# A change to a kernel

A Trainium2 kernel in Tile. Each change is traced through the code before it is run; then its result is given, and at the end why.

## The inputs

From the reference program:

~~~python
D_MODEL = 1024
BATCH = 1
SEQ = 512
DEPTH = 2
N_MIXERS = 2
N_A_LAYERS = (DEPTH + 1) // 2
N_B_LAYERS = DEPTH // 2
DIL_CONFIGS = ((128, 1), (512, 4), (2048, 16))
N_GROUPS = len(DIL_CONFIGS)
A_HEADS = 8
A_HEAD_DIM = 128
A_WIDTH = A_HEADS * A_HEAD_DIM
A_QKV_COLS = 3 * N_GROUPS * A_WIDTH
B_HEADS = 8
Q_LORA = 256
KV_LORA = 128
NOPE_DIM = 128
ROPE_DIM = 64
V_DIM = 128
QK_DIM = NOPE_DIM + ROPE_DIM
B_IN_COLS = Q_LORA + KV_LORA + ROPE_DIM
D_FF = 4 * D_MODEL
ROPE_THETA = 10000.0
EPS = 1e-6
Q_BLOCK = 128
NEG_FILL = -1e30
DEPTH_2 = 1
D_MIX = D_MODEL
D_ATTN = D_MIX // 2
D_LRU = D_MIX - D_ATTN
HEAD_DIM = 64
V_DIM_2 = 2 * HEAD_DIM
N_ATTN_HEADS = D_ATTN // V_DIM_2
N_LRU_BLOCKS = 8
LRU_BLOCK = D_LRU // N_LRU_BLOCKS
CONV_WIDTH = 4
CONV_PAD = (CONV_WIDTH // 2, CONV_WIDTH - 1 - CONV_WIDTH // 2)
LRU_C = 8.0
MIX_IN = 3 * D_ATTN + 2 * D_LRU
D_FF_2 = ((8 * D_MODEL // 3 + 127) // 128) * 128
N_SUB = 3
_first_inputs = second_inputs
def setup_inputs(seed=0):
    out = dict(first_inputs(seed))
    for name, value in second_inputs(seed + 1).items():
        if name != "x":
            out[name + "_2"] = value
    return out
def setup_inputs(seed=0):
    import zlib
    import numpy as np
    out = dict(_drawn_inputs(seed))
    spreads = {}
    factors = {'norm_mix': 3.663,
     'a_q_gain': 8.0,
     'a_k_gain': 8.0,
     'b_q_a_gain': 8.0,
     'b_kv_a_gain': 4.324,
     'b_q_gain': 8.0,
     'b_k_gain': 8.0,
     'b_ada_2': 4.08,
     'norm_g_2': 4.033,
     'lru_lambda_2': 25.167,
     'conv_w_2': 5.209,
     'conv_b_2': 8.0,
     'lru_w_gate_2': 5.924,
     'lru_b_gate_2': 8.0}
    for name, (base, spread) in spreads.items():
        noise = np.random.default_rng([zlib.crc32(name.encode()), seed]).standard_normal(out[name].shape)
        drawn = base * np.exp(spread * noise) if base else spread * noise
        out[name] = __import__('jax').numpy.asarray(drawn.astype(out[name].dtype))
    for name, factor in factors.items():
        out[name] = (out[name] * factor).astype(out[name].dtype)
    return out
~~~

## The kernel

This version passes the check below. Parts that the changes do not touch are left out, as marked.

~~~python
import math
import numpy as np
import concourse.bass as bass
import concourse.tile as tile
from concourse import mybir
from concourse.masks import make_identity
F32 = mybir.dt.float32
F32R = mybir.dt.float32r
I32 = mybir.dt.int32
AF = mybir.ActivationFunctionType
ALU = mybir.AluOpType
AX = mybir.AxisListType
DRAM = bass.MemoryType.DRAM
PSUM = bass.MemoryType.PSUM
P = 128
S = 512
NB = S // P
D = 1024
KD = D // P
EPS = 1e-6
NEG = -1e30
D_FF = 4096
D_FF2 = 2816
def constants():
    f4 = np.float32
    p = np.arange(P)
    blk = np.arange(NB)
    nat = blk[:, None] * P + p[None, :]
    kv0 = (nat + 64) % S
    g1 = 4 * p[None, :] + blk[:, None]
    def table(order, d):
        freqs = f4(10000.0) ** (-np.arange(0, d, 2, dtype=f4) / f4(d))
        ang = order.astype(f4)[..., None] * freqs.astype(f4)
        c, s = np.cos(ang), np.sin(ang)
        both = np.stack([np.concatenate([c, c], -1), np.concatenate([-s, s], -1)], 0)
        return np.ascontiguousarray(both.transpose(0, 2, 1, 3)).astype(f4)
    rope_a = np.stack([table(o, 128) for o in (nat, kv0, g1)], 0)
    rope_b = table(nat, 64)
    m0 = [np.where(np.abs(nat[b][:, None] - kv0[c % NB][None]) <= 64, 0.0, NEG)
          for b, c in ((0, -1), (0, 0), (1, 0), (1, 1), (3, 2), (3, 3))]
    m1 = np.where(np.abs(p[:, None] - p[None]) <= 64, 0.0, NEG)
    m2 = np.where(p[:, None] % 4 == p[None] % 4, 0.0, NEG)
    masks = np.concatenate(m0 + [m1, m2], 1).astype(f4)
    inv = (10000.0 ** (-np.arange(0, 64, 2, dtype=np.float64) / 64)).astype(f4)
    return {"k_rope_a": rope_a, "k_rope_b": rope_b, "k_masks": masks, "k_inv": inv}
def drain(gen):
    for _ in gen:
        pass
def chain(*gens):
    for g in gens:
        yield from g
class Ahead:
    def __init__(self, thunks):
        self.rest = iter(thunks)
        self.ready = next(self.rest)()
    def __call__(self):
        got, more = self.ready, next(self.rest, None)
        self.ready = more and more()
        return got
def weave(main, *sides):
    for _ in main:
        for s in sides:
            next(s, None)
class Net:
    def __init__(self, ctx, tc, a):
# ... lines 66 to 69 left out
        self.const = ent(tc.tile_pool(name="const", bufs=1))
        self.wp = ent(tc.tile_pool(name="wp", bufs=5))
        self.nrm = ent(tc.tile_pool(name="nrm", bufs=1))
        self.ps = ent(tc.tile_pool(name="ps", bufs=4, space=PSUM))
        self.dram = ent(tc.tile_pool(name="scr", bufs=1, space=DRAM))
        c = self.const
        self.ident = c.tile([P, P], F32, name="ident")
        make_identity(nc, self.ident)
        self.ones = c.tile([P, P], F32R, name="ones")
        nc.gpsimd.tensor_scalar(out=self.ones, in0=self.ident, scalar1=0.0, scalar2=1.0, op0=ALU.mult, op1=ALU.add)
        self.mhalf = c.tile([P, 16], F32, name="mhalf")
        nc.gpsimd.memset(self.mhalf, -0.5)
        self.x = c.tile([P, NB, D], F32, name="x_sb")
        self.hTh = c.tile([P, KD, S + 64], F32R, name="hTh")
        self.hTl = c.tile([P, KD, S + 64], F32R, name="hTl")
        self.lru = None
        self.late = []
    def weight(self, src, eng=None):
        nc = self.nc
        _, m, n = src.shape
        sz = m * n
        raw = self.wp.tile([P, 1024], F32, name="w_raw", tag="w_raw", bufs=3)
        r = raw[:, :sz].rearrange("p (a b) -> p a b", a=m)
        nc.sync.dma_start(out=r, in_=src)
        hi = self.wp.tile([P, 1024], F32R, name="w_hi", tag="w_hi")
        lo = self.wp.tile([P, 1024], F32R, name="w_lo", tag="w_lo")
        nc.scalar.copy(out=hi[:, :sz], in_=raw[:, :sz])
        (eng or nc.vector).tensor_tensor(out=lo[:, :sz], in0=raw[:, :sz], in1=hi[:, :sz].bitcast(F32), op=ALU.subtract)
        v = lambda t: t[:, :sz].rearrange("p (a b) -> p a b", a=m)
        return v(hi), v(lo)
    def cols(self, w, c0, n=256, eng=None):
        kt = w.shape[0] // P
        step = 1024 // n
        r = w.rearrange("(k p) n -> p k n", p=P)
        return [(k, self.weight(r[:, k:min(k + step, kt), c0:c0 + n], eng)) for k in range(0, kt, step)]
    def mm3(self, ps, lh, ll, rh, rl, start, stop):
        mm = self.nc.tensor.matmul
        mm(ps, lh, rl, start=start, stop=False)
        mm(ps, ll, rh, start=False, stop=False)
        mm(ps, lh, rh, start=False, stop=stop)
    def psum(self, tag, bufs):
        return self.ps.tile([P, 512], F32, name="ps_" + tag, tag=tag, bufs=bufs)
    def bank(self):
        return self.psum("mm", 4)
    def tbank(self):
        return self.psum("tr", 2)
    def abank(self):
        return self.psum("at", 2)
    def split(self, hi, lo, src):
        self.nc.scalar.copy(out=hi, in_=src)
        self.nc.vector.tensor_tensor(out=lo, in0=src, in1=hi.bitcast(F32), op=ALU.subtract)
    def linear_T(self, ps, tiles, c, n=P, hT=None, t0=0, tn=S):
        hh, hl = hT or (self.hTh, self.hTl)
        last = tiles[-1][0] + tiles[-1][1][0].shape[1] - 1
        for k0, (wh, wl) in tiles:
            for kk in range(wh.shape[1]):
                k = k0 + kk
                self.mm3(ps, wh[:, kk, c:c + n], wl[:, kk, c:c + n], hh[:, k, t0:t0 + tn], hl[:, k, t0:t0 + tn],
                         k == 0, k == last)
    def linear_N(self, ps, tiles, tok, c, n, hT=None):
        hh, hl = hT or (self.hTh, self.hTl)
        last = tiles[-1][0] + tiles[-1][1][0].shape[1] - 1
        for k0, (wh, wl) in tiles:
            for kk in range(wh.shape[1]):
                k = k0 + kk
                self.mm3(ps, tok(hh, k), tok(hl, k), wh[:, kk, c:c + n], wl[:, kk, c:c + n], k == 0, k == last)
    def halves(self, parts):
        banks = [self.bank() for _ in parts]
        for t0 in (0, S // 2):
            for ps, (wt, c) in zip(banks, parts):
                self.linear_T(ps[:, t0:t0 + S // 2], wt, c, t0=t0, tn=S // 2)
        return banks
    def bcast(self, row, name, bufs=2, pool=None, n=D):
        t = (pool or self.nrm).tile([P, n], F32, name=name, tag=name, bufs=bufs)
        self.nc.sync.dma_start(out=t, in_=row.partition_broadcast(P))
        return t
    def rpow(self, out, ms, eps=EPS):
        n = ms.shape[1]
        self.nc.gpsimd.tensor_scalar(out=ms, in0=ms, scalar1=eps, scalar2=None, op0=ALU.add)
        self.nc.gpsimd.tensor_tensor(out=out, in0=ms, in1=self.mhalf[:, :n], op=ALU.pow)
    def squares(self, ms, hf, src):
        self.nc.scalar.activation(out=self.junk(), in_=src, func=AF.Square, scale=1.0 / 32.0, accum_out=ms[:, hf:hf + 1])
    def row_rstd(self, ms):
        rs = self.nrm.tile([P, 1], F32, name="rs", tag="rs", bufs=4)
        self.nc.gpsimd.tensor_scalar(out=rs, in0=ms[:, 0:1], scalar1=ms[:, 1:2], scalar2=EPS, op0=ALU.add, op1=ALU.add)
        self.nc.gpsimd.tensor_tensor(out=rs, in0=rs, in1=self.mhalf[:, 0:1], op=ALU.pow)
        return rs
    def pair(self):
        return self.nrm.tile([P, 2], F32, name="ms", tag="ms", bufs=3 * NB)
    def norm_to_hT(self, gain, shift=None):
        nc = self.nc
        mss = [self.pair() for _ in range(NB)]
        def half(b, hf):
# ... lines 163 to 167 left out
            h = self.nrm.tile([P, D], F32, name="h_nrm", tag="h_nrm", bufs=2)
# ... lines 169 to 178 left out
    def flush(self, keep=0):
        while len(self.late) > keep:
            self.late.pop(0)()
    def to_T(self, h, b, j):
        nc = self.nc
        t = self.abank() if j else self.tbank()
        for q in range(4):
            nc.tensor.transpose(t[:, q * P:(q + 1) * P], h[:, (4 * j + q) * P:(4 * j + q + 1) * P], self.ident)
        v = t.rearrange("p (k t) -> p k t", k=4)
        ks, ts = slice(4 * j, 4 * j + 4), slice(b * P, (b + 1) * P)
        self.split(self.hTh[:, ks, ts], self.hTl[:, ks, ts], v)
    def ffn_relu(self, pool, w1, w2, fill):
        nc = self.nc
        nch = D_FF // 512
        def up(c):
            ah = pool.tile([P, 4, 512], F32R, name="ah", tag="ah")
            al = pool.tile([P, 4, 512], F32R, name="al", tag="al")
# ... lines 196 to 199 left out
            for j, wt in enumerate(wts):
                for m in range(2):
# ... lines 202 to 206 left out
                    r = pool.tile([P, 512], F32, name="r", tag="r", bufs=2)
                    a2 = pool.tile([P, 512], F32, name="a2", tag="a2", bufs=2)
# ... lines 209 to 212 left out
        def down(c, hid):
            wt = self.rows(w2, c * 4, 4)
            for _ in self.accumulate(hid, wt, self.add_x):
                next(fill, None)
        def last(hids):
            for _ in self.finish(w2, hids, lambda ps, b, hf: self.add_x(ps, b, hf, True)):
                next(fill, None)
        self.chunked(nch, up, down, last)
    def rows(self, w, k0, n):
        r = w.rearrange("(k p) n -> p k n", p=P)
        return [(k, self.weight(r[:, k0 + k:k0 + k + 1, :])) for k in range(n)]
    def accumulate(self, hid, wt, sink):
        ah, al = hid
        tok = lambda b: (lambda t, k: t[:, k, b * P:(b + 1) * P])
        for b in range(NB):
            for hf in range(2):
                ps = self.bank()
                self.linear_N(ps, wt, tok(b), hf * 512, 512, (ah, al))
                sink(ps, b, hf)
                yield
    def add_x(self, ps, b, hf, last=False):
        xs = self.x[:, b, hf * 512:(hf + 1) * 512]
        self.nc.vector.tensor_tensor(out=xs, in0=ps, in1=xs, op=ALU.add)
        if last:
            self.done(b, hf)
    def chunked(self, nch, up, down, last):
        prev = up(0)
        for c in range(1, nch):
            hid = up(c)
            if c < nch - 1:
                down(c - 1, prev)
                prev = hid
        last((prev, hid))
    def finish(self, w, hids, sink):
        r = w.rearrange("(k p) n -> p k n", p=P)
        n = 4 * len(hids)
        k0 = w.shape[0] // P - n
        for hf in range(2):
            cs = slice(hf * 512, (hf + 1) * 512)
            wt = [self.weight(r[:, k0 + k:k0 + k + 2, cs]) for k in range(0, n, 2)]
            for b in range(NB):
                ps = self.bank()
                bs = slice(b * P, (b + 1) * P)
                for k in range(n):
                    (ah, al), (wh, wl) = hids[k // 4], wt[k // 2]
                    self.mm3(ps, ah[:, k % 4, bs], al[:, k % 4, bs], wh[:, k % 2, :], wl[:, k % 2, :],
                             k == 0, k == n - 1)
                sink(ps, b, hf)
                yield
    def mixer_a(self, pool):
        nc, a = self.nc, self.a
        tabs = self.dram.tile([3, 2, 2, P, NB, P], F32, name="tab_a")
        masks = pool.tile([P, 1024], F32, name="masks", tag="masks", bufs=1)
        mask0 = [masks[:, 0:512], None, masks[:, 256:768]]
        mask12 = [None, masks[:, 768:896], masks[:, 896:1024]]
        w = a["a_w_qkv"][0]
        wo = a["a_w_o"][0].rearrange("(k p) n -> p k n", p=P)
        nat = lambda t, k, b: t[:, k, b * P:(b + 1) * P]
        shifted = lambda t, k, b: t[:, k, 64 + b * P:64 + (b + 1) * P]
        strided = lambda t, k, b: t[:, k, b:S:4]
        toks = [(nat, shifted, shifted), (strided,) * 3, (strided,) * 3]
        st_dram = self.dram.tile([4, 2, 4, S], F32, name="st_a")
        f_dram = self.dram.tile([4, 4, NB, P], F32, name="f_a")
        def table(qd, g, wh, cs, gb):
            t = pool.tile([P, NB, P], F32, name="tab", tag="tab", bufs=6)
            if qd:
                nc.sync.dma_start(out=t, in_=tabs[g, wh, cs])
                return t
            nc.sync.dma_start(out=t, in_=a["k_rope_a"][(wh, 2, 2)[g], cs])
            nc.gpsimd.tensor_tensor(out=t, in0=t, in1=gb[:, cs:cs + 1, :].to_broadcast([P, NB, P]), op=ALU.mult)
            nc.gpsimd.dma_start(out=tabs[g, wh, cs], in_=t)
            return t
        def tables(qd, g):
            tab = {}
            for wh in range(2):
                gb = None
                if qd == 0:
                    gain = a["a_q_gain" if wh == 0 else "a_k_gain"][0, g]
                    gb = pool.tile([P, 2, P], F32, name="gb", tag="pr", bufs=4)
                    nc.sync.dma_start(out=gb[:, 0, :], in_=gain.partition_broadcast(P))
                    nc.sync.dma_start(out=gb[:, 1, 0:64], in_=gain[64:128].partition_broadcast(P))
                    nc.sync.dma_start(out=gb[:, 1, 64:128], in_=gain[0:64].partition_broadcast(P))
                for cs in range(2):
                    tab[wh, cs] = table(qd, g, wh, cs, gb)
            return tab
        def rotate(u, wh, bp, ps, tab):
            heads = ps.rearrange("p (n d) -> p n d", d=P)
            ss = pool.tile([P, 4], F32, name="ss", tag="ss", bufs=4)
            t1 = pool.tile([P, 512], F32, name="t1", tag="t1", bufs=4)
            t2 = pool.tile([P, 512], F32, name="t2", tag="t2", bufs=1)
            sc = 1.0 if wh == 0 else 1.0 / math.sqrt(128.0)
            for n in range(4):
                nc.scalar.activation(out=t2[:, n * P:(n + 1) * P], in_=heads[:, n, :], func=AF.Square, scale=sc,
                                     accum_out=ss[:, n:n + 1])
            if wh == 0:
                self.rpow(u["rq"][:, 4 * bp:4 * bp + 4], ss, EPS * P)
                y = ps
            else:
                rk = pool.tile([P, 4], F32, name="rk", tag="rk", bufs=2)
                self.rpow(rk, ss)
                y = pool.tile([P, 512], F32, name="yk", tag="yk", bufs=1)
                for n in range(4):
                    nc.scalar.activation(out=y[:, n * P:(n + 1) * P], in_=heads[:, n, :], func=AF.Copy,
                                         scale=rk[:, n:n + 1])
            cb = tab[wh, 0][:, 2 * bp:2 * bp + 2, :].unsqueeze(2).to_broadcast([P, 2, 2, P])
            sb = tab[wh, 1][:, 2 * bp:2 * bp + 2, :].rearrange("p b (e i) -> p b e i", e=2)
            sb = sb.unsqueeze(2).to_broadcast([P, 2, 2, 2, 64])
            v4 = lambda t: t.rearrange("p (b h d) -> p b h d", b=2, h=2)
            v5 = lambda t: t.rearrange("p (b h e i) -> p b h e i", b=2, h=2, e=2)
            nc.vector.tensor_tensor(out=v4(t1), in0=v4(y), in1=cb, op=ALU.mult)
            nc.vector.tensor_tensor(out=v5(t2), in0=v5(y)[:, :, :, ::-1, :], in1=sb, op=ALU.mult)
            nc.vector.tensor_tensor(out=t1, in0=t1, in1=t2, op=ALU.add)
            return t1
        def turn(u, dst, pre):
            for h in range(2):
                t = self.tbank()
                for b in range(NB):
                    n = (b % 2) * 2 + h
                    nc.tensor.transpose(t[:, b * P:(b + 1) * P], pre[b // 2][:, n * P:(n + 1) * P], self.ident)
                o = pool.tile([P, S], F32, name=dst, tag=dst, bufs=3)
                nc.scalar.copy(out=o, in_=t)
                u[dst][h] = o
        def project(qd, g, u):
            wt = self.cols(w, g * D + qd * 256, eng=nc.gpsimd if (qd, g) == (0, 1) else None)
            tab = tables(qd, g)
            u["rq"] = pool.tile([P, 8], F32, name="rq", tag="rq", bufs=3)
            pre = {}
            for wh in range(3):
                if wh:
                    wt = self.cols(w, (wh * 3 + g) * D + qd * 256)
                if wh == 2:
                    u["v"] = pool.tile([P, NB, 256], F32, name="v", tag="v", bufs=2)
                for bp in range(2):
                    ps = self.bank()
                    for i in range(2):
                        b = 2 * bp + i
                        self.linear_N(ps[:, i * 256:(i + 1) * 256], wt, lambda t, k: toks[g][wh](t, k, b), 0, 256)
                        if i == 0:
                            yield
                    if wh == 2:
                        nc.scalar.copy(out=u["v"][:, 2 * bp:2 * bp + 2, :], in_=ps.rearrange("p (b n) -> p b n", b=2))
                    else:
                        pre[wh, bp] = rotate(u, wh, bp, ps, tab)
                    if wh == 1 and bp == 1:
                        turn(u, "qT", (pre[0, 0], pre[0, 1]))
                    yield
            u["kpre"] = (pre[1, 0], pre[1, 1])
        def softmax(u, g, h, s0, st):
            kpb = 1 if g else 2
            bpb = 4 // kpb
            nb, den = st[:, 0, h], st[:, 1, h]
            v = lambda t: t.rearrange("p (b k) -> p b k", b=bpb)
            qT, kT, rq = u["qT"][h], u["kT"][h], u["rq"].rearrange("p (b h) -> p h b", h=2)[:, h]
            sc = self.abank()
            for i in range(bpb):
                b = s0 + i
                lhs = qT[:, b * P:(b + 1) * P]
                if g or b:
                    k0 = (b if g else b - 1) * P
                    nc.tensor.matmul(sc[:, i * kpb * P:(i + 1) * kpb * P], lhs, kT[:, k0:k0 + kpb * P],
                                     start=True, stop=True)
                else:
                    nc.tensor.matmul(sc[:, 0:P], lhs, kT[:, 384:512], start=True, stop=True)
                    nc.tensor.matmul(sc[:, P:256], lhs, kT[:, 0:P], start=True, stop=True)
            pr = pool.tile([P, 512], F32, name="pr", tag="pr", bufs=4)
            mx = pool.tile([P, NB], F32, name="mx", tag="mx", bufs=4)
            mk = mask12[g].unsqueeze(1).to_broadcast([P, NB, P]) if g else v(mask0[s0])
            nc.vector.tensor_tensor(out=v(pr), in0=v(sc), in1=mk, op=ALU.add)
            bs = slice(s0, s0 + bpb)
            nc.vector.tensor_reduce(out=mx[:, bs], in_=v(pr), axis=AX.X, op=ALU.max, negate=True)
            nc.vector.tensor_tensor(out=nb[:, bs], in0=mx[:, bs], in1=rq[:, bs], op=ALU.mult)
            for i in range(bpb):
                b = s0 + i
                nc.scalar.activation(out=v(pr)[:, i, :], in_=v(pr)[:, i, :], func=AF.Exp, bias=nb[:, b:b + 1],
                                     scale=rq[:, b:b + 1], accum_out=den[:, b:b + 1])
            return pr
        def flip(pr):
            t = self.tbank()
            for n in range(4):
                nc.tensor.transpose(t[:, n * P:(n + 1) * P], pr[:, n * P:(n + 1) * P], self.ident)
            pt = pool.tile([P, 512], F32, name="pt", tag="pt", bufs=2)
            nc.scalar.copy(out=pt, in_=t)
            return pt
        def values(u, g, h, pts):
            kpb = 1 if g else 2
            pv = self.abank()
            for b in range(NB):
                for i in range(kpb):
                    n = b * kpb + i
                    nc.tensor.matmul(pv[:, b * P:(b + 1) * P],
                                     u["v"][:, (b if g else (b - 1 + i) % NB), h * P:(h + 1) * P],
                                     pts[n // 4][:, (n % 4) * P:(n % 4 + 1) * P], start=i == 0, stop=i == kpb - 1)
            return pv
        def attend_strided(qd, g, u, og):
            turn(u, "kT", u["kpre"])
            yield
            st = pool.tile([P, 2, 2, NB], F32, name="st", tag="st", bufs=3)
            prs = []
            for h in range(2):
                prs.append(softmax(u, g, h, 0, st))
                yield
            nc.sync.dma_start(out=st_dram[qd, g - 1].rearrange("n (p b) -> p n b", b=NB),
                              in_=st.rearrange("p s h b -> p (s h) b"))
            pts = []
            for h in range(2):
                pts.append(flip(prs[h]))
                yield
                yield
            for h in range(2):
                pv = values(u, g, h, [pts[h]])
                o = pool.tile([P, S], F32, name="og", tag="og", bufs=4)
                nc.scalar.copy(out=o.rearrange("p (m r) -> p r m", r=4), in_=pv.rearrange("p (r m) -> p r m", r=4))
                og[g, h] = o
                yield
                yield
        def attend_local(qd, u, og):
            turn(u, "kT", u["kpre"])
            s = pool.tile([P, 2, 2, 8], F32, name="cs", tag="cs", bufs=1)
            nc.sync.dma_start(out=s.rearrange("p g s n -> p (g s n)"),
                              in_=st_dram[qd].rearrange("g n (b p) -> p (g n b)", p=P))
            yield
            st = pool.tile([P, 2, 2, NB], F32, name="st", tag="st", bufs=3)
            prs = []
            for h in range(2):
                for s0 in (0, 2):
                    prs.append(softmax(u, 0, h, s0, st))
                    yield
            own = st.rearrange("p s h b -> p s (h b)")
            T = lambda n, name: pool.tile([P, n, 8], F32, name=name, tag=name, bufs=1)
            lo, e, dn = T(1, "clo"), T(3, "ce"), T(3, "cd")
            tt = nc.vector.tensor_tensor
            tt(out=lo[:, 0], in0=s[:, 0, 0], in1=s[:, 1, 0], op=ALU.min)
            tt(out=lo[:, 0], in0=lo[:, 0], in1=own[:, 0], op=ALU.min)
            tt(out=e[:, 0:2], in0=lo.to_broadcast([P, 2, 8]), in1=s[:, :, 0], op=ALU.subtract)
            tt(out=e[:, 2], in0=lo[:, 0], in1=own[:, 0], op=ALU.subtract)
            nc.scalar.activation(out=e, in_=e, func=AF.Exp)
            tt(out=dn[:, 0:2], in0=e[:, 0:2], in1=s[:, :, 1], op=ALU.mult)
            tt(out=dn[:, 2], in0=e[:, 2], in1=own[:, 1], op=ALU.mult)
            tt(out=lo[:, 0], in0=dn[:, 0], in1=dn[:, 1], op=ALU.add)
            tt(out=lo[:, 0], in0=lo[:, 0], in1=dn[:, 2], op=ALU.add)
            nc.vector.reciprocal(out=lo, in_=lo)
            tt(out=e, in0=e, in1=lo.to_broadcast([P, 3, 8]), op=ALU.mult)
            t = self.tbank()
            nc.tensor.transpose(t[0:16, 0:P], e[:, 0:2].rearrange("p g n -> p (g n)"), self.ident)
            row = pool.tile([16, P], F32, name="crow", tag="crow", bufs=1)
            nc.scalar.copy(out=row, in_=t[0:16, 0:P])
            nc.sync.dma_start(out=f_dram[qd].rearrange("n b p -> (n b) p"), in_=row)
            fs = {}
            for h in range(2):
                for g in (1, 2):
                    f = pool.tile([P, S], F32, name="f", tag="f", bufs=3)
                    nc.sync.dma_start(out=f, in_=f_dram[qd, (g - 1) * 2 + h].rearrange("b p -> (b p)").partition_broadcast(P))
                    fs[g, h] = f
            yield
            for h in range(2):
                pts = []
                for n in range(2):
                    pr = prs[2 * h + n]
                    for i in range(2):
                        b = 2 * n + i
                        nc.vector.tensor_scalar(out=pr[:, i * 256:(i + 1) * 256], in0=pr[:, i * 256:(i + 1) * 256],
                                                scalar1=e[:, 2, h * NB + b:h * NB + b + 1], scalar2=None, op0=ALU.mult)
                    pts.append(flip(pr))
                    yield
                pv = values(u, 0, h, pts)
                for g in (1, 2):
                    tt(out=og[g, h], in0=og[g, h], in1=fs[g, h], op=ALU.mult)
                    tt(out=og[g, h], in0=og[1, h] if g == 2 else pv, in1=og[g, h], op=ALU.add)
                oh = pool.tile([P, S], F32R, name="oh", tag="oh", bufs=2)
                ol = pool.tile([P, S], F32R, name="ol", tag="ol", bufs=2)
                self.split(oh, ol, og[2, h])
                u["o", h] = (oh, ol)
                yield
        side, post = iter(()), iter(())
        for qd in range(4):
            og = {}
            for g in (1, 2, 0):
                u = {"qT": [None, None], "kT": [None, None]}
                for _ in project(qd, g, u):
                    next(post, None)
                    next(side, None)
                if g == 1 and qd == 0:
                    nc.sync.dma_start(out=masks, in_=a["k_masks"])
                    for t in (self.hTh, self.hTl):
                        nc.scalar.copy(out=t[:, :, S:S + 64], in_=t[:, :, 0:64].bitcast(F32))
                drain(side)
                drain(post)
                if g:
                    side = attend_strided(qd, g, u, og)
                else:
                    side = attend_local(qd, u, og)
                if g == 1 and qd in (1, 2):
                    post = self.out_pair(wo, qd - 1, last)
                if g == 0 and qd == 3:
                    post = self.out_pair(wo, 2, last)
                if g == 0:
                    last = u
# ... lines 510 to 514 left out
        drain(side)
        drain(self.out_pair(wo, 3, last))
    def out_pair(self, wo, pr, u):
        wt = [self.weight(wo[:, 2 * pr + i:2 * pr + i + 1, :]) for i in range(2)]
        nat = lambda h, e, b: u["o", h][e][:, b * P:(b + 1) * P]
        for b in range(NB):
            for hf in range(2):
                ps = self.bank()
                for h, (wh, wl) in enumerate(wt):
                    c = slice(hf * 512, (hf + 1) * 512)
                    self.mm3(ps, nat(h, 0, b), nat(h, 1, b), wh[:, 0, c], wl[:, 0, c], h == 0, h == 1)
                self.add_x(ps, b, hf, pr == 3)
                yield
    def mixer_b(self, pool):
        nc, a = self.nc, self.a
        T = lambda shape, name, bufs, dt=F32: pool.tile(shape, dt, name=name, tag=name, bufs=bufs)
        nat = lambda t, k, b: t[:, k, b * P:(b + 1) * P]
        blk = lambda b: (lambda t, k: nat(t, k, b))
        gqa = self.bcast(a["b_q_a_gain"][0], "gqa", 1, pool, 256)
        gkva = self.bcast(a["b_kv_a_gain"][0], "gkva", 1, pool, 128)
        tab, gn = {}, {}
        for n, name in (("q", "b_q_gain"), ("k", "b_k_gain")):
            gain = a[name][0]
# ... lines 538 to 552 left out
        wt = self.cols(a["b_w_in"][0], 0, 448)
# ... lines 554 to 577 left out
        wo = a["b_w_o"][0].rearrange("(k p) n -> p k n", p=P)
        def prep(pr, u):
            wkt = [(2, self.weight(wkv[:, pr * 512:(pr + 1) * 512].unsqueeze(1)))]
            qn, kn = (self.nrm.tile([P, D], F32, name="h_nrm", tag="h_nrm", bufs=2).rearrange(
# ... lines 582 to 586 left out
            def turned(n, h):
                src, srcr = {"q": (qn, qr), "k": (kn, krh)}[n]
                t = self.tbank()
                for b in range(NB):
                    s = src[:, b, h, :] if h < 2 else srcr[:, b].rearrange("p h d -> p (h d)")
                    nc.tensor.transpose(t[:, b * P:(b + 1) * P], s, self.ident)
                hi, lo = T([P, S], f"{n}Th", 4, F32R), T([P, S], f"{n}Tl", 4, F32R)
                self.split(hi, lo, t)
                u[n, h] = (hi, lo)
# ... lines 596 to 639 left out
        def scores(u, h, b):
# ... lines 641 to 654 left out
            return pr
        def turn(h, b, pr):
            t = self.tbank()
            for c in range(4):
                nc.tensor.transpose(t[:, c * P:(c + 1) * P], pr[:, c * P:(c + 1) * P], self.ident)
            ks, bs = slice(0, 4), slice(b * P, (b + 1) * P)
            self.split(self.hTh[:, ks, bs], self.hTl[:, ks, bs], t.rearrange("p (c t) -> p c t", c=4))
        def values(u, h):
            ps = self.bank()
            for c in range(4):
                self.mm3(ps, u["vh"][:, c, h, :], u["vl"][:, c, h, :], self.hTh[:, c, 0:S],
                         self.hTl[:, c, 0:S], c == 0, c == 3)
            o = T([P, S], "boh", 3, F32R), T([P, S], "bol", 3, F32R)
            self.split(o[0], o[1], ps)
            u["o", h] = o
# ... lines 670 to 676 left out
        kg, kt = T([P, NB, 64], "kg", 1), T([P, NB, 64], "sqj", 1)
# ... lines 678 to 680 left out
        for _ in range(9):
# ... lines 682 to 684 left out
        for slot in range(4 * 8 + 4):
# ... lines 686 to 704 left out
    def ada_steps(self, pool, part):
        nc, a = self.nc, self.a
        if part == 0:
            self.ada = self.dram.tile([9, D], F32, name="ada")
            self.cond = self.const.tile([P, KD], F32, name="cond")
# ... lines 710 to 713 left out
        T = lambda n, name, bufs, dt=F32: pool.tile([n, 512], dt, name=name, tag=name, bufs=bufs)
        for n in range(9 * part, 9 * part + 9):
# ... lines 716 to 724 left out
            for k0 in range(0, KD, 2):
                raw = pool.tile([P, 2, 512], F32, name="ada_w", tag="ada_w", bufs=2)
# ... lines 727 to 764 left out
        def half(b, hf, y):
            c = slice(hf * 512, (hf + 1) * 512)
            self.squares(mss[b], hf, y[:, c])
            (nc.vector if hf else nc.gpsimd).tensor_tensor(out=y[:, c], in0=y[:, c], in1=gate[:, c], op=ALU.mult)
            if hf == 0:
                return
            rs = self.row_rstd(mss[b])
            for n in range(2):
                c = slice(n * 512, (n + 1) * 512)
                xs = self.x[:, b, c]
                nc.vector.scalar_tensor_tensor(out=xs, in0=y[:, c], scalar=rs, in1=xs, op0=ALU.mult, op1=ALU.add)
                self.done(b, n)
        return half
    def swiglu(self, pool, j, w_in, w_out):
        nc = self.nc
        gate = self.bcast(self.ada[3 * j + 2], "gate", 1, pool)
        y = pool.tile([P, NB, D], F32, name="y", tag="y", bufs=1)
        add = self.residual(gate)
        chunks = [(0, 2)] + [(c, 4) for c in range(2, D_FF2 // P, 4)]
        def up(c):
            k0, n = chunks[c]
            ah = pool.tile([P, 4, 512], F32R, name="gh", tag="gh")
            al = pool.tile([P, 4, 512], F32R, name="gl", tag="gl")
            for i in range(n // 2):
# ... lines 789 to 792 left out
                for m in range(2):
# ... lines 794 to 799 left out
                    r = pool.tile([P, 512], F32, name="sg", tag="sg", bufs=2)
# ... lines 801 to 803 left out
            return ah, al
        def sink(c, last=False):
            def go(ps, b, hf):
                ys = y[:, b, hf * 512:(hf + 1) * 512]
                if c:
                    nc.vector.tensor_tensor(out=ys, in0=ps, in1=ys, op=ALU.add)
                else:
                    nc.scalar.copy(out=ys, in_=ps)
                if last:
                    add(b, hf, y[:, b, :])
            return go
        def down(c, hid):
            k0, n = chunks[c]
            drain(self.accumulate(hid, self.rows(w_out, k0, n), sink(c)))
        self.chunked(len(chunks), up, down, lambda hids: drain(self.finish(w_out, hids, sink(1, True))))
    def lru_constants(self, pool):
        nc, a = self.nc, self.a
        K = lambda shape, name: self.const.tile(shape, F32, name=name)
        T = lambda shape, name: pool.tile(shape, F32, name=name, tag=name, bufs=1)
        gb, cw, cb = K([P, 4, 4], "gbias"), K([P, 4, 4], "cw"), K([P, 4], "cb")
# ... lines 824 to 848 left out
    def recurrence(self, pool, ahead, rec):
        nc, a = self.nc, self.a
        v, act, pl = nc.vector, nc.scalar.activation, nc.gpsimd
        gb, cw, cb, pos, ngt = self.lru
        T = lambda n, bufs, cols=S: pool.tile([P, cols], F32, name=n, tag=n, bufs=bufs)
        wv = a["lru_w_gate_2"][0].rearrange("d g (c e) i j -> e i (d g) c j", e=2)
        xcs, gws = {}, {}
        def project_x(c2):
            gw = pool.tile([P, 4, 2, P], F32, name="gw", tag="gw", bufs=1)
# ... lines 858 to 919 left out
        def project_y(c2):
            wy = ahead()
            for m in range(2):
                c = 2 * c2 + m
                py = self.bank()
                self.linear_T(py, wy, m * P)
                gy = T("xp", 1, S + 3)[:, 0:S]
                act(out=gy, in_=py, func=AF.Gelu_apprx_tanh)
                v.tensor_tensor(out=rec[:, c, :], in0=rec[:, c, :], in1=gy, op=ALU.mult)
                yield
        return project_x, scans, project_y
    def rope_c(self, pool):
        nc, a = self.nc, self.a
        v = nc.vector
        T = lambda shape, name, dt=F32: pool.tile(shape, dt, name=name, tag=name, bufs=1)
# ... lines 935 to 944 left out
        c1 = 6.28125
# ... lines 946 to 951 left out
        cos, sin = (self.const.tile([P, NB, 64], F32, name=n) for n in ("cosc", "sinc"))
# ... lines 953 to 964 left out
        lam = self.const.tile([P, 1], F32, name="lamd")
# ... lines 966 to 968 left out
        sg = self.const.tile([P, P], F32, name="sgc")
# ... lines 970 to 972 left out
    def mixer_c(self, pool):
        nc, a, tc = self.nc, self.a, self.tc
        v = nc.vector
        T = lambda shape, name, bufs, dt=F32: pool.tile(shape, dt, name=name, tag=name, bufs=bufs)
# ... lines 977 to 980 left out
        nat = lambda t, k, b: t[:, k, b * P:(b + 1) * P]
        qkv = [[wh * 512 + hp * 256 for wh in range(3)] for hp in range(2)]
        ahead = Ahead([lambda c0=c0: self.cols(w, c0)
                       for c0 in qkv[0][:1] + [1536] + qkv[0][1:] + [1792] + qkv[1] + [2048, 2304]])
        def project(hp, u):
            u["v"] = T([P, NB, 256], "cv", 2)
            for wh in range(3):
                wt = ahead()
                pre = []
                for bp in range(2):
                    ps = self.bank()
                    for i in range(2):
                        b = 2 * bp + i
                        self.linear_N(ps[:, i * 256:(i + 1) * 256], wt, lambda t, k: nat(t, k, b), 0, 256)
                    if wh == 2:
                        nc.scalar.copy(out=u["v"][:, 2 * bp:2 * bp + 2, :], in_=ps.rearrange("p (b n) -> p b n", b=2))
                        yield
                        continue
                    t1, t2 = T([P, 512], "ct1", 2), T([P, 512], "ct2", 1)
                    v4 = lambda t: t.rearrange("p (b m d) -> p b m d", b=2, m=4)
                    v5 = lambda t: t.rearrange("p (b m e i) -> p b m e i", b=2, m=4, e=2)
                    bs = slice(2 * bp, 2 * bp + 2)
                    cb = cos[:, bs, :].unsqueeze(2).to_broadcast([P, 2, 4, 64])
                    sb = sin[:, bs, :].rearrange("p b (e i) -> p b e i", e=2).unsqueeze(2)
                    v.tensor_tensor(out=v4(t1), in0=v4(ps), in1=cb, op=ALU.mult)
                    v.tensor_tensor(out=v5(t2), in0=v5(ps)[:, :, :, ::-1, :], in1=sb.to_broadcast([P, 2, 4, 2, 32]),
                                    op=ALU.mult)
                    v.tensor_tensor(out=t1, in0=t1, in1=t2, op=ALU.add)
                    pre.append(t1)
                    yield
                if wh < 2:
                    for h in range(2):
                        t = self.tbank()
                        for b in range(NB):
                            n = (b % 2) * 256 + h * P
                            nc.tensor.transpose(t[:, b * P:(b + 1) * P], pre[b // 2][:, n:n + P], self.ident)
                        n = "qk"[wh]
                        hi, lo = T([P, S], f"c{n}h", 3, F32R), T([P, S], f"c{n}l", 3, F32R)
                        self.split(hi, lo, t)
                        u[n, h] = (hi, lo)
                    yield
        def scores(ap, u, h, b):
# ... lines 1023 to 1029 left out
            mx = ap.tile([P, 2], F32, name="cmx", tag="cmx", bufs=4)
            den = ap.tile([P, 2], F32, name="cden", tag="cden", bufs=4)
            pr = [ap.tile([P, S], F32, name="cp", tag="cp", bufs=3) for m in range(2)]
# ... lines 1033 to 1043 left out
        def values(ap, u, h, b, pr, po):
            t = self.tbank()
            for c in range(4):
                nc.tensor.transpose(t[:, c * P:(c + 1) * P], pr[:, c * P:(c + 1) * P], self.ident)
            wt = ap.tile([P, S], F32, name="cwt", tag="cwt", bufs=1)
            nc.scalar.copy(out=wt, in_=t)
            for c in range(4):
                nc.tensor.matmul(po[:, b * P:(b + 1) * P], wt[:, c * P:(c + 1) * P], u["v"][:, c, h * P:(h + 1) * P],
                                 start=c == 0, stop=c == 3)
        def finish(ap, hd, po):
            ss = ap.tile([P, 4], F32, name="css", tag="css", bufs=2)
# ... lines 1055 to 1059 left out
            rs = ap.tile([P, 4], F32, name="crs", tag="crs", bufs=2)
# ... lines 1061 to 1097 left out
        with tc.tile_pool(name="catt", bufs=1, reuse_waits="tile") as ap:
            with tc.tile_pool(name="lru", bufs=1, reuse_waits="tile") as lp:
# ... lines 1100 to 1114 left out
            with tc.tile_pool(name="cout", bufs=1, reuse_waits="tile") as op:
                y = op.tile([P, NB, D], F32, name="cy")
# ... lines 1117 to 1120 left out
                for k in range(2):
                    self.split(self.hTh[:, k, 0:S], self.hTl[:, k, 0:S], att[:, k, :])
                def out(k0):
                    wt = self.rows(wm, k0, 4)
                    for b in range(NB):
# ... lines 1126 to 1139 left out
def body(ctx, tc, a, out, stages=None):
# ... lines 1141 to 1144 left out
    for n, st in enumerate(stages):
        after = (stages + (None,))[n + 1]
        with tc.tile_pool(name="st" + st, bufs=2, reuse_waits="tile") as pool:
            tag, bufs = {"A": ("t2", 1), "B": ("bpr", 3), "F": ("r", 2), "G": ("sg", 2), "C": ("ct2", 1)}[st[0]]
            net.junk = lambda: pool.tile([P, 512], F32, name=tag, tag=tag, bufs=bufs)
# ... lines 1150 to 1174 left out
            if net.lru is None:
                with tc.tile_pool(name="ctab", bufs=1, reuse_waits="tile") as tp:
# ... lines 1177 to 1184 left out
def kernel(**inputs):
    from contextlib import ExitStack
    import concourse.bacc as bacc
    from concourse.bass_utils import run_bass_kernel_spmd
    nc = bacc.Bacc("TRN2", target_bir_lowering=False, num_devices=1)
    arrays = {k: np.ascontiguousarray(v) for k, v in inputs.items()}
    arrays.update(constants())
    aps = {k: nc.dram_tensor(k, v.shape, mybir.dt.from_np(v.dtype), kind="ExternalInput").ap()
           for k, v in arrays.items()}
    out = nc.dram_tensor("out_0_dram", (1, S, D), F32, kind="ExternalOutput").ap()
# ... lines 1195 to 1200 left out
~~~

## The check

Each version is built for the chip and then run in the instruction-level simulator with its race detector on. The run must end, and the outputs must be finite and agree with the reference within bounds. A version can fail by a data race, a semaphore race, a deadlock, NaN or inf, wrong values, a read of memory that it has not written, or a refusal by the build. The simulator fills memory that was never written with NaN and refuses most reads of bytes that still belong to an earlier tile. Tile gives a tile its slot at its first write; tiles of one tag take their slots in the order in which the code first writes them, while other ready work may be reordered; a deadlock over slots is found when the kernel is built.

## Change 1, to the kernel above

~~~diff
--- before.py
+++ after.py
@@ -84,13 +84,15 @@
         self.hTl = c.tile([P, KD, S + 64], F32R, name="hTl")
         self.lru = None
         self.late = []
-    def weight(self, src, eng=None):
+    def weight(self, *srcs, eng=None):
         nc = self.nc
-        _, m, n = src.shape
+        _, m, n = srcs[0].shape
+        n *= len(srcs)
         sz = m * n
         raw = self.wp.tile([P, 1024], F32, name="w_raw", tag="w_raw", bufs=3)
-        r = raw[:, :sz].rearrange("p (a b) -> p a b", a=m)
-        nc.sync.dma_start(out=r, in_=src)
+        r = raw[:, :sz].rearrange("p (a c b) -> p a c b", a=m, c=len(srcs))
+        for c, src in enumerate(srcs):
+            nc.sync.dma_start(out=r[:, :, c, :], in_=src)
         hi = self.wp.tile([P, 1024], F32R, name="w_hi", tag="w_hi")
         lo = self.wp.tile([P, 1024], F32R, name="w_lo", tag="w_lo")
         nc.scalar.copy(out=hi[:, :sz], in_=raw[:, :sz])
@@ -101,7 +103,7 @@
         kt = w.shape[0] // P
         step = 1024 // n
         r = w.rearrange("(k p) n -> p k n", p=P)
-        return [(k, self.weight(r[:, k:min(k + step, kt), c0:c0 + n], eng)) for k in range(0, kt, step)]
+        return [(k, self.weight(r[:, k:min(k + step, kt), c0:c0 + n], eng=eng)) for k in range(0, kt, step)]
     def mm3(self, ps, lh, ll, rh, rl, start, stop):
         mm = self.nc.tensor.matmul
         mm(ps, lh, rl, start=start, stop=False)
@@ -270,7 +272,7 @@
         nat = lambda t, k, b: t[:, k, b * P:(b + 1) * P]
         shifted = lambda t, k, b: t[:, k, 64 + b * P:64 + (b + 1) * P]
         strided = lambda t, k, b: t[:, k, b:S:4]
-        toks = [(nat, shifted, shifted), (strided,) * 3, (strided,) * 3]
+        toks = nat, shifted, shifted
         st_dram = self.dram.tile([4, 2, 4, S], F32, name="st_a")
         f_dram = self.dram.tile([4, 4, NB, P], F32, name="f_a")
         def table(qd, g, wh, cs, gb):
@@ -323,30 +325,92 @@
             nc.vector.tensor_tensor(out=v5(t2), in0=v5(y)[:, :, :, ::-1, :], in1=sb, op=ALU.mult)
             nc.vector.tensor_tensor(out=t1, in0=t1, in1=t2, op=ALU.add)
             return t1
-        def turn(u, dst, pre):
+        def rotate_pair(u, b, ps, tab):
+            heads = ps.rearrange("p (n d) -> p n d", d=P)
+            ss = pool.tile([P, 4], F32, name="ss", tag="ss", bufs=4)
+            t1 = pool.tile([P, 512], F32, name="t1", tag="t1", bufs=4)
+            t2 = pool.tile([P, 512], F32, name="t2", tag="t2", bufs=1)
+            for n in range(4):
+                nc.scalar.activation(out=t2[:, n * P:(n + 1) * P], in_=heads[:, n, :], func=AF.Square,
+                                     scale=1.0 if n < 2 else 1.0 / math.sqrt(128.0), accum_out=ss[:, n:n + 1])
+            rk = pool.tile([P, 4], F32, name="rk", tag="rk", bufs=2)
+            self.rpow(u["rq"][:, 2 * b:2 * b + 2], ss[:, 0:2], EPS * P)
+            self.rpow(rk[:, 0:2], ss[:, 2:4])
+            yk = pool.tile([P, 512], F32, name="yk", tag="yk", bufs=1)
+            for n in range(2):
+                nc.scalar.activation(out=yk[:, n * P:(n + 1) * P], in_=heads[:, 2 + n, :], func=AF.Copy,
+                                     scale=rk[:, n:n + 1])
+            v3 = lambda t: t.rearrange("p (h d) -> p h d", h=2)
+            v4 = lambda t: t.rearrange("p (h e i) -> p h e i", h=2, e=2)
+            for wh, y in enumerate((ps[:, 0:256], yk[:, 0:256])):
+                c = slice(wh * 256, wh * 256 + 256)
+                cb = tab[wh, 0][:, b:b + 1, :].to_broadcast([P, 2, P])
+                sb = tab[wh, 1][:, b, :].rearrange("p (e i) -> p e i", e=2).unsqueeze(1).to_broadcast([P, 2, 2, 64])
+                nc.vector.tensor_tensor(out=v3(t1[:, c]), in0=v3(y), in1=cb, op=ALU.mult)
+                nc.vector.tensor_tensor(out=v4(t2[:, c]), in0=v4(y)[:, :, ::-1, :], in1=sb, op=ALU.mult)
+            nc.vector.tensor_tensor(out=t1, in0=t1, in1=t2, op=ALU.add)
+            return t1
+        def turn(u, dst, pick):
             for h in range(2):
                 t = self.tbank()
                 for b in range(NB):
-                    n = (b % 2) * 2 + h
-                    nc.tensor.transpose(t[:, b * P:(b + 1) * P], pre[b // 2][:, n * P:(n + 1) * P], self.ident)
+                    nc.tensor.transpose(t[:, b * P:(b + 1) * P], pick(b, h), self.ident)
                 o = pool.tile([P, S], F32, name=dst, tag=dst, bufs=3)
                 nc.scalar.copy(out=o, in_=t)
                 u[dst][h] = o
-        def project(qd, g, u):
-            wt = self.cols(w, g * D + qd * 256, eng=nc.gpsimd if (qd, g) == (0, 1) else None)
+        wr = w.rearrange("(k p) n -> p k n", p=P)
+        def wide(c0, c1, eng=None):
+            return [(k, self.weight(wr[:, k:k + 2, c0:c0 + 256], wr[:, k:k + 2, c1:c1 + 256], eng=eng))
+                    for k in range(0, KD, 2)]
+        def both(wt, bp):
+            banks = [self.bank(), self.bank()]
+            for k0, (wh, wl) in wt:
+                for i, ps in enumerate(banks):
+                    for kk in range(2):
+                        k, b = k0 + kk, 2 * bp + i
+                        self.mm3(ps, strided(self.hTh, k, b), strided(self.hTl, k, b), wh[:, kk, :], wl[:, kk, :],
+                                 k == 0, k == KD - 1)
+                if k0 < KD - 2:
+                    yield
+            yield banks
+        def project_strided(qd, g, u, vs):
+            c0 = g * D + qd * 256
+            wt = wide(c0, 3 * D + c0, nc.gpsimd if (qd, g) == (0, 1) else None)
             tab = tables(qd, g)
             u["rq"] = pool.tile([P, 8], F32, name="rq", tag="rq", bufs=3)
+            pre = []
+            for bp in range(2):
+                for banks in both(wt, bp):
+                    if banks:
+                        pre += [rotate_pair(u, 2 * bp + i, ps, tab) for i, ps in enumerate(banks)]
+                    yield
+            u["pre"] = lambda wh: lambda b, h: pre[b][:, (2 * wh + h) * P:(2 * wh + h + 1) * P]
+            if g == 1:
+                wt = wide(7 * D + qd * 256, 8 * D + qd * 256)
+                v12 = pool.tile([P, NB, 512], F32, name="v12", tag="v12", bufs=1)
+                for bp in range(2):
+                    for banks in both(wt, bp):
+                        for i, ps in enumerate(banks or ()):
+                            nc.scalar.copy(out=v12[:, 2 * bp + i, :], in_=ps)
+                        yield
+                vs[1], vs[2] = v12[:, :, 0:256], v12[:, :, 256:512]
+            u["v"] = vs[g]
+        def project(qd, u):
+            wt = self.cols(w, qd * 256)
+            tab = tables(qd, 0)
+            u["rq"] = pool.tile([P, 8], F32, name="rq", tag="rq", bufs=3)
             pre = {}
+            pick = lambda wh: lambda b, h: pre[wh, b // 2][:, ((b % 2) * 2 + h) * P:((b % 2) * 2 + h + 1) * P]
             for wh in range(3):
                 if wh:
-                    wt = self.cols(w, (wh * 3 + g) * D + qd * 256)
+                    wt = self.cols(w, wh * 3 * D + qd * 256)
                 if wh == 2:
-                    u["v"] = pool.tile([P, NB, 256], F32, name="v", tag="v", bufs=2)
+                    u["v"] = pool.tile([P, NB, 256], F32, name="v", tag="v", bufs=1)
                 for bp in range(2):
                     ps = self.bank()
                     for i in range(2):
                         b = 2 * bp + i
-                        self.linear_N(ps[:, i * 256:(i + 1) * 256], wt, lambda t, k: toks[g][wh](t, k, b), 0, 256)
+                        self.linear_N(ps[:, i * 256:(i + 1) * 256], wt, lambda t, k: toks[wh](t, k, b), 0, 256)
                         if i == 0:
                             yield
                     if wh == 2:
@@ -354,9 +418,9 @@
                     else:
                         pre[wh, bp] = rotate(u, wh, bp, ps, tab)
                     if wh == 1 and bp == 1:
-                        turn(u, "qT", (pre[0, 0], pre[0, 1]))
+                        turn(u, "qT", pick(0))
                     yield
-            u["kpre"] = (pre[1, 0], pre[1, 1])
+            u["pre"] = pick
         def softmax(u, g, h, s0, st):
             kpb = 1 if g else 2
             bpb = 4 // kpb
@@ -404,8 +468,9 @@
                                      pts[n // 4][:, (n % 4) * P:(n % 4 + 1) * P], start=i == 0, stop=i == kpb - 1)
             return pv
         def attend_strided(qd, g, u, og):
-            turn(u, "kT", u["kpre"])
-            yield
+            for wh, n in enumerate("qk"):
+                turn(u, n + "T", u["pre"](wh))
+                yield
             st = pool.tile([P, 2, 2, NB], F32, name="st", tag="st", bufs=3)
             prs = []
             for h in range(2):
@@ -417,16 +482,14 @@
             for h in range(2):
                 pts.append(flip(prs[h]))
                 yield
-                yield
             for h in range(2):
                 pv = values(u, g, h, [pts[h]])
                 o = pool.tile([P, S], F32, name="og", tag="og", bufs=4)
                 nc.scalar.copy(out=o.rearrange("p (m r) -> p r m", r=4), in_=pv.rearrange("p (r m) -> p r m", r=4))
                 og[g, h] = o
                 yield
-                yield
         def attend_local(qd, u, og):
-            turn(u, "kT", u["kpre"])
+            turn(u, "kT", u["pre"](1))
             s = pool.tile([P, 2, 2, 8], F32, name="cs", tag="cs", bufs=1)
             nc.sync.dma_start(out=s.rearrange("p g s n -> p (g s n)"),
                               in_=st_dram[qd].rearrange("g n (b p) -> p (g n b)", p=P))
@@ -485,10 +548,10 @@
                 yield
         side, post = iter(()), iter(())
         for qd in range(4):
-            og = {}
+            og, vs = {}, {}
             for g in (1, 2, 0):
                 u = {"qT": [None, None], "kT": [None, None]}
-                for _ in project(qd, g, u):
+                for _ in project_strided(qd, g, u, vs) if g else project(qd, u):
                     next(post, None)
                     next(side, None)
                 if g == 1 and qd == 0:
@@ -1186,7 +1249,7 @@
     from contextlib import ExitStack
     import concourse.bacc as bacc
     from concourse.bass_utils import run_bass_kernel_spmd
-    nc = bacc.Bacc("TRN2", target_bir_lowering=False, num_devices=1)
+    nc = bacc.Bacc("TRN2", target_bir_lowering=False, num_devices=1, dynamic_dma_scratch_size=8192)
     arrays = {k: np.ascontiguousarray(v) for k, v in inputs.items()}
     arrays.update(constants())
     aps = {k: nc.dram_tensor(k, v.shape, mybir.dt.from_np(v.dtype), kind="ExternalInput").ap()
~~~

### Trace

1. Hunks in order.
 - `weight(*srcs, eng=None)`: one `w_raw`/`w_hi`/`w_lo` tile is filled by one DMA per source. `cols` now passes `eng` by keyword.
 - `toks` becomes one triple.
 - `rotate_pair` is new: tags `ss`, `t1`, `t2`, `rk`, `yk`. `turn` takes a pick function.
 - `wide`, `both` and `project_strided` are new: `wp` tiles, two `mm` banks per `both`, and tag `v12` (bufs=1).
 - `project` handles g=0 only, and `v` goes to bufs=1.
 - `attend_strided` turns q and k itself and drops two kinds of yield. `attend_local` uses `u["pre"](1)`.
 - The main loop picks the projector and keeps `vs`.
 - The DMA scratch size is set to 8192.

2. `weight` shapes. For `wide`, each source is [128, 2, 256], so m=2, n=512 and sz=1024, exactly the tile. `r[:, :, c, :]` is [128, 2, 256], and the two DMAs cover columns 0..255 and 256..511 of each k row. The ScalarE copy reads all 1024 columns after both writes. With one source, n stays unchanged. The printed calls pass `eng` by keyword. Closed by `n *= len(srcs)`.

3. `rotate_pair` operands. `ps` holds q heads 0,1 and k heads 2,3 for one b. `rq[:, 2b:2b+2]` fits softmax's `"p (b h) -> p h b"`. The k half reads `yk[:, 0:256]`, which the two Copy activations write. Both halves of `t1` and `t2` are written before the final add. Each VectorE multiply reads at most one PSUM tensor, as the Trainium skill's "PSUM — Partial Sum Buffer" requires. The GpSimd `rpow` calls read `ss`, `ms` and `mhalf`, all in SBUF. Picks (2·wh+h)·128 reach columns 384..512 at most. Values and placement hold.

4. Accumulation in `both`. Each bank takes its own start at k==0 and stop at k==7. The two banks are separate tiles, so one start cannot clear the other's bits. `ps` spans 512 fp32, one whole bank. Closed by `banks = [self.bank(), self.bank()]`.

5. Could `t1` (bufs=4) lock, now that the turns moved into the side? After `project_strided(qd, 2, ...)`, four `pre` tiles are live. `project(qd, u)` yields once, and the side turns q. The first `rotate` then wants a fifth `t1` before the code issues the k turn. The k transposes need `tr` banks, freed by ScalarE copies of the q turn, and `kT` slots. None of these needs the new `t1`. They are ready work that may be placed first, and they release `pre[0]`. No cycle.

6. `v12` with bufs=1: its readers are `values` for g=1 and g=2 of the same qd. The g=2 side is drained after `project(qd, u)`, before the next qd's copies. `v` with bufs=1: its readers in `attend_local(qd)` are drained after `project_strided(qd+1, 1, ...)`, before the next `v` is written. `qT` with bufs=3: the g=0 turn comes after seven side steps, and both strided softmaxes end in step four. These close.

7. Weight slots within one strided projection. `wp` has bufs=5 for `w_hi` and `w_lo`. `wide` makes KD/2 = 4 tiles (k=0,2,4,6), and all four are read in bp=0 and again in bp=1. For g=1 the second `wide` is asked for after both bp passes in code. Its tiles take slot five and then those freed by bp=1. No other `wp` user is interleaved there: the side is attention and `post` is empty. Fine.

8. What happens where `post` is live? It is set by `if g == 1 and qd in (1, 2): post = self.out_pair(wo, qd - 1, last)`. The next loop, qd=1 and g=2, runs `project_strided(1, 2, ...)` with `next(post, None)` after every yield.
 - Before the first yield: wide tiles W0..W3 are made and take four `w_hi` slots.
 - The first `next(post)` runs `wt = [self.weight(...) for i in range(2)]`, giving O0 and O1. O0 takes slot five. O1 needs the release of some W tile.
 - Each W's last reader is in bp=1. W0 is released after the bp=1, k0=0 matmuls.

 The replaced code held two tiles per `cols`, so two plus two fitted in five. Now the count is 4+2 = 6.

9. Can bp=1 run before O1 is ready? It needs `mm` banks, of which there are 4. `both` yields at k0=0, 2, 4 and then with the banks, so four times per bp. The `mm` tiles in code order are:
 - X0, X1: bp=0, first written in trip 1.
 - A, B, C, D: one per `next(post)` after trips 1 to 4.
 - X2, X3: bp=1, first written in trip 5.

 A and B take the two remaining banks. Their h=0 matmuls need only O0 and can start. C and D wait for X0 and X1. The bp=0 matmuls of W1..W3 may move ahead of the blocked ones, `rotate_pair` reads X0 and X1, and both are released. C and D then take them through their h=0 matmuls.

10. All four banks now belong to A, B, C and D. Each is released only after `add_x`, which reads the finished sum. That sum needs the h=1 `mm3` with O1 (`for h, (wh, wl) in enumerate(wt)`). O1's first write (`nc.scalar.copy(out=hi...)`) waits for a W tile. A W tile waits for bp=1's matmuls into X2 or X3. X2 waits for one of A..D. The ring is O1 → W0 → X2 → A → O1.

11. Could reordering break the ring? Tiles of one tag are first written in code order, so X2 cannot pass A..D, and O1 has no other slot. The other W tiles also have bp=1 readers. Side work uses `tr` and `at` banks only and no `wp` tile, so it frees nothing here. Is `last` valid at that point? `attend_local(0)` was drained before `post` was set, so `o` exists and O0's matmuls are not blocked by it. The ring stands on every order.

12. Remaining places. Main growth is `v12` 8192 bytes against one `v` slot of 4096 removed, with scratch made smaller; no sum can be formed because tiles are left out. Left-out mixer lines 510 to 514 follow the choice of `post` and are not guessed at; the ring uses only printed lines.

13. Weighing: shapes, values and bank flags hold. The one fault is the slot cycle at qd=1, g=2, between `w_hi` (6 live, 5 slots) and `mm` (4 banks held by `out_pair`). It should appear when the kernel is built, before any value is computed. Forecast: deadlock.

Verdict before the run: it deadlocks (chance of passing: 5 in 100).

### Result

The version deadlocked.

~~~text
DeadlockException: Deadlock detected!
Tile gain_8653 (needed by I-8654, InstDMACopy from kernel.py::146) is waiting for a slot of tag 'gain' (without tag= or offset=, a tile's tag is its name) of pool 'nrm' (bufs=2); all of that tag's slots are held by gain_190, gain_5910.
Tile tab_2307 (needed by I-2308, InstDMACopy from kernel.py::281) is waiting for a slot of tag 'tab' (without tag= or offset=, a tile's tag is its name) of pool 'stA' (bufs=6); all of that tag's slots are held by tab_1940, tab_1942, tab_1944, tab_1946, tab_2303, tab_2305.
Tile w_hi_1971 (needed by I-1973, InstTensorCopy from kernel.py::98) is waiting for a slot of tag 'w_hi' (without tag= or offset=, a tile's tag is its name) of pool 'wp' (bufs=5); all of that tag's slots are held by w_hi_1915, w_hi_1922, w_hi_1929, w_hi_1936, w_hi_1965.
Tile w_raw_2491 (needed by I-2492, InstDMACopy from kernel.py::95) is waiting for a slot of tag 'w_raw' (without tag= or offset=, a tile's tag is its name) of pool 'wp' (bufs=3); all of that tag's slots are held by w_raw_1969, w_raw_2291, w_raw_2297.
Tile ps_tr_2387 (needed by I-2388, InstMatmult from kernel.py::357) is waiting for a slot of tag 'tr' of pool 'ps' (bufs=2); all of that tag's slots are held by ps_tr_2337, ps_tr_2344.
Tile ps_mm_2140 (needed by I-2142, InstMatmult from kernel.py::109) is waiting for a slot of tag 'mm' of pool 'ps' (bufs=4); all of that tag's slots are held by ps_mm_1975, ps_mm_2009, ps_mm_2043, ps_mm_2118.
If the tiles on a line above must be live at the same time, raise bufs= for their tag or give some of them another tag.
  line 1258, in kernel: with tile.TileContext(nc) as tc:
~~~

## Trying a fix

Steps 8 to 11 found this ring: w_hi_1971 is O1, facing four wide tiles and O0 (w_hi_1965); ps_mm_2140 is X2, facing A to D (1975, 2009, 2043, 2118). A repair must start `post` beside `project`, where only two weight tiles live, without more SBUF.

~~~diff
--- before.py
+++ after.py
@@ -565,5 +565,5 @@
                 else:
                     side = attend_local(qd, u, og)
-                if g == 1 and qd in (1, 2):
+                if g == 2 and qd in (1, 2):
                     post = self.out_pair(wo, qd - 1, last)
                 if g == 0 and qd == 3:
~~~

`out_pair(wo, qd - 1, last)` now runs beside `project(qd, u)`: two `cols` tiles plus O0 and O1 make four in five slots, and the next `cols` follows the last reads of the previous one. `last` and its `oh`/`ol` stay until `drain(post)`. No memory is added. The `t1` inversion of step 5 now meets `post`, but its k turn needs neither `mm` nor `wp`. Left-out lines 510 to 514 and later faults remain the risk. Chance of passing: 84 in 100.

The patched version passed the check.

The run confirms that starting `post` at g=2 breaks the ring, with no memory added; the patched version was not run on a chip. It cures the fault, and `project(qd, u)` yields twelve times, enough for the eight steps of `out_pair`. The word "must" before the patch is too strong: draining `post` before `project_strided(qd, 2, ...)` would also keep the two sets of weight tiles apart without more SBUF, though it was not run. What it gives up is the overlap of `out_pair` with `project_strided(qd, 2, ...)`. A sixth `wp` slot would cost 8192 bytes per partition, and no run shows whether that fits.

## Why change 1 failed

The deciding rule comes from the stated check: tiles of one tag are first written in code order. Work that is ready may move, but a later tile of a tag may not take a slot ahead of an earlier one.

Before the change `cols` held two tiles, and `out_pair` asked for two more, so 2 + 2 fitted in five. That room protected the old placement of `post`.

On a chip. The build stops while the instructions are being ordered, so no program exists and nothing reaches a chip.

The trace in hindsight. Steps 8 to 11 decided it, and they hold. The build's message also settles the question of step 11, whether reordering could break the ring. The `t1` question of step 5 does not appear in that message; the patched version, which keeps that order of code and passes, bears out its answer. Step 12 left the space total open, and the pass shows that the change fits, since the patch adds no tile. Lines 510 to 514 stay unseen; the message shows the ring as the printed lines give it.

To carry over. When a change makes a projection hold more weight tiles through two passes, add the tiles requested by every generator woven into it, and check whether the banks those generators claim must be freed before the second pass can release a weight slot.
